# A change to a kernel

A Trainium2 kernel in Tile. Each change is traced through the code before it is run; then its result is given, and at the end why.

## The inputs

From the reference program:

~~~python
D_MODEL = 1024
BATCH = 1
SEQ = 512
DEPTH = 2
N_EVEN = (DEPTH + 1) // 2
N_ODD = DEPTH // 2
D_FF = 2816
RMS_EPS = 1e-6
ROPE_THETA = 10000.0
GLA_HEADS = 4
GLA_DK = 64
GLA_DV = 128
GLA_GATE_RANK = 16
GLA_GATE_TAU = 16.0
GLA_CHUNK = 64
POOL_WINDOWS = (2, 4, 8, 16)
POOL_GROUPS = 4
POOL_GROUP_DIM = 128
POOL_DIM = POOL_GROUPS * POOL_GROUP_DIM
ATT_HEADS = 8
ATT_KV_HEADS = 2
ATT_HEAD_DIM = 128
IDX_HEADS = 4
IDX_DIM = 64
TOPK_MAX = 256
Q_BLOCK = 128
EVEN_SIZES = (GLA_HEADS * GLA_DK, GLA_HEADS * GLA_DK, GLA_HEADS * GLA_DV, GLA_HEADS * GLA_DV, GLA_GATE_RANK, POOL_DIM)
EVEN_IN = sum(EVEN_SIZES)
EVEN_SPLITS = tuple(int(s) for s in np.cumsum(EVEN_SIZES)[:-1])
EVEN_MIX = GLA_HEADS * GLA_DV + POOL_DIM
ODD_SIZES = (ATT_HEADS * ATT_HEAD_DIM, ATT_KV_HEADS * ATT_HEAD_DIM, ATT_KV_HEADS * ATT_HEAD_DIM, IDX_HEADS * IDX_DIM, IDX_DIM, IDX_HEADS)
ODD_IN = sum(ODD_SIZES)
ODD_SPLITS = tuple(int(s) for s in np.cumsum(ODD_SIZES)[:-1])
def setup_inputs(seed: int = 0) -> dict:
    key = jax.random.key(seed)
    ks = jax.random.split(key, 20)
    f32 = jnp.float32
    def nrm(k, shape, scale):
        return jax.random.normal(k, shape, f32) * scale
    def gain(k, shape):
        return 1.0 + 0.02 * jax.random.normal(k, shape, f32)
    x = jax.random.normal(ks[0], (BATCH, SEQ, D_MODEL), f32)
    positions = jnp.broadcast_to(jnp.arange(SEQ, dtype=jnp.int32)[None, :], (BATCH, SEQ)).astype(jnp.int32)
    return {
        "x": x,
        "positions": positions,
        "ffn1_norm": gain(ks[1], (DEPTH, D_MODEL)),
        "ffn1_wi": nrm(ks[2], (DEPTH, D_MODEL, 2 * D_FF), D_MODEL ** -0.5),
        "ffn1_wo": nrm(ks[3], (DEPTH, D_FF, D_MODEL), D_FF ** -0.5),
        "mix_norm": gain(ks[4], (DEPTH, D_MODEL)),
        "ffn2_norm": gain(ks[5], (DEPTH, D_MODEL)),
        "ffn2_wi": nrm(ks[6], (DEPTH, D_MODEL, 2 * D_FF), D_MODEL ** -0.5),
        "ffn2_wo": nrm(ks[7], (DEPTH, D_FF, D_MODEL), D_FF ** -0.5),
        "even_w_in": nrm(ks[8], (N_EVEN, D_MODEL, EVEN_IN), D_MODEL ** -0.5),
        "gla_gate_w": nrm(ks[9], (N_EVEN, GLA_GATE_RANK, GLA_HEADS * GLA_DK), GLA_GATE_RANK ** -0.5),
        "gla_gate_b": nrm(ks[10], (N_EVEN, GLA_HEADS * GLA_DK), 0.1),
        "gla_out_norm": gain(ks[11], (N_EVEN, GLA_HEADS * GLA_DV)),
        "pool_w": nrm(ks[12], (N_EVEN, POOL_GROUPS, POOL_GROUP_DIM, POOL_GROUP_DIM), POOL_GROUP_DIM ** -0.5),
        "pool_scale": gain(ks[13], (N_EVEN, POOL_DIM)),
        "even_w_out": nrm(ks[14], (N_EVEN, EVEN_MIX, D_MODEL), EVEN_MIX ** -0.5),
        "odd_w_in": nrm(ks[15], (N_ODD, D_MODEL, ODD_IN), D_MODEL ** -0.5),
        "odd_w_out": nrm(ks[16], (N_ODD, ODD_MIX, D_MODEL), ODD_MIX ** -0.5),
        "final_norm": gain(ks[17], (D_MODEL,)),
    }
def setup_inputs(seed=0):
    import zlib
    import numpy as np
    out = dict(_drawn_inputs(seed))
    spreads = {}
    factors = {'ffn1_norm': 3.321,
     'ffn2_norm': 12.792,
     'gla_gate_b': 2.713,
     'gla_out_norm': 69.184,
     'pool_scale': 48.109,
     'final_norm': 23.562,
     'odd_w_in': 4.149,
     'odd_w_out': 4.071}
    for name, (base, spread) in spreads.items():
        noise = np.random.default_rng([zlib.crc32(name.encode()), seed]).standard_normal(out[name].shape)
        drawn = base * np.exp(spread * noise) if base else spread * noise
        out[name] = __import__('jax').numpy.asarray(drawn.astype(out[name].dtype))
    for name, factor in factors.items():
        out[name] = (out[name] * factor).astype(out[name].dtype)
    return out
~~~

## The kernel

This version passes the check below. Parts that the changes do not touch are left out, as marked.

~~~python
import math
from contextlib import ExitStack
import numpy as np
import concourse.bass as bass
import concourse.tile as tile
from concourse import mybir
from concourse._compat import with_exitstack
F32 = mybir.dt.float32
F32R = mybir.dt.float32r
I32 = mybir.dt.int32
U8 = mybir.dt.uint8
AF = mybir.ActivationFunctionType
ALU = mybir.AluOpType
P = 128
S = 512
D = 1024
KD = D // P
DFF = 2816
NF = DFF // P
HF = NF // 2
WRAW = 2
EPS = 1e-6
NEG_FILL = -3.0e38
NEG_TAKEN = -3.4e38
NEG_BIAS = -1.0e30
LEVELS = (64, 32, 16, 8, 4, 2)
WINDOWS = (2, 4, 8, 16)
MAGIC = 12582912.0
def _parts(value, bits):
    out, r = [], value
    for b in bits:
        q = 2.0 ** (math.floor(math.log2(abs(r))) - b + 1)
        p = math.floor(r / q) * q if b < 24 else r
        out.append(float(np.float32(p)))
        r -= out[-1]
    return out
TWO_PI = 2.0 * math.pi
BIG = TWO_PI * 4096.0
BIG_PARTS = _parts(BIG, (7, 7, 8, 24))
PI_PARTS = _parts(TWO_PI, (10, 10, 24))
C_GAIN = {"f1_0": 0, "mix_0": 8, "f2_0": 16, "f1_1": 24, "mix_1": 32, "f2_1": 40, "fin": 48}
C_GB = 56
C_ON = 58
C_PS = 62
C_INVA = 66
C_INVI = 67
C_SGNA = 68
C_SGNI = 69
C_CNT = 70
NCST = 86
@with_exitstack
def trunk(ctx, tc, xT, pos, wi, wo, wev, walr, gw, pw, wevo, wod, wodx, wodo, cst, cident, cperm, cscan, clev, ccaus,
          out):
    nc = tc.nc
    V, A, G, T = nc.vector, nc.scalar, nc.gpsimd, nc.tensor
    ctx.enter_context(tc.manual_schedule())
    const = ctx.enter_context(tc.tile_pool(name="const", bufs=1))
    wpool = ctx.enter_context(tc.tile_pool(name="wpool", bufs=2))
    hgpool = ctx.enter_context(tc.tile_pool(name="hgpool", bufs=1))
    small = ctx.enter_context(tc.tile_pool(name="small", bufs=2))
    psum = ctx.enter_context(tc.tile_pool(name="psum", bufs=8, space=bass.MemoryType.PSUM))
    nps = [0]
    def bank(name="ps"):
        nps[0] += 1
        return psum.tile([P, S], F32, tag="ps", name=f"{name}{nps[0]}")
    chunks = []
    def ffn_chunks(i):
        for half in range(2):
            chunks.extend((wi[i, half * HF + f], V) for f in range(HF))
            chunks.extend((wo[i, half, c, :, 0:min(16, KD * HF - 16 * c) * P], V) for c in range(6))
    ffn_chunks(0)
    EVEN0 = len(chunks)
    chunks.append((walr, V))
    chunks.extend((wev[c], G if c else V) for c in range(8))
    chunks.extend((wevo[c], V if c > 1 else G) for c in range(4))
    ffn_chunks(1)
    ffn_chunks(2)
    chunks.append((wod[0], V))
    chunks.append((wodx, V))
    chunks.extend((wod[c], G) for c in (1, 6, 2, 3, 4, 5))
    chunks.extend((wodo[c], V if c > 1 else G) for c in range(4))
    ffn_chunks(3)
    halved = {1, EVEN0 + 1}
    raws, parts = {}, {}
    at = {"load": 0, "split": 0, "use": 0}
    def w_tile():
        c = at["load"]
        raws[c] = wpool.tile([P, 2048], F32, tag="wraw", name=f"wr{c}", bufs=WRAW)
        at["load"] += 1
        return raws[c]
    def w_load():
        if at["load"] < len(chunks):
            src = chunks[at["load"]][0]
            nc.sync.dma_start(w_tile()[:, 0:src.shape[-1]], src)
    def w_split(pieces=None, before=None):
        c = at["split"]
        if c >= len(chunks):
            return
        at["split"] += 1
        src, eng = chunks[c]
        hi = wpool.tile([P, 2048], F32R, tag="whi", name=f"wh{c}")
        lo = wpool.tile([P, 2048], F32R, tag="wlo", name=f"wl{c}")
        raw = raws.pop(c)
        parts[c] = (hi, lo)
        if pieces is None:
            n = src.shape[-1] // (2 if c in halved else 1)
            pieces = [(p, p + n) for p in range(0, src.shape[-1], n)]
        for n, (p0, p1) in enumerate(pieces):
            if before is not None:
                before(n)
            A.activation(hi[:, p0:p1], raw[:, p0:p1], AF.Copy)
            eng.tensor_tensor(lo[:, p0:p1], raw[:, p0:p1], hi[:, p0:p1], op=ALU.subtract)
        w_load()
    def w_get():
        at["use"] += 1
        return parts.pop(at["use"] - 1)
    def mm3(ps, st, mv, start, stop):
        T.matmul(ps, st[0], mv[0], start=start, stop=False)
        T.matmul(ps, st[0], mv[1], start=False, stop=False)
        T.matmul(ps, st[1], mv[0], start=False, stop=stop)
    def col(pair, a, b):
        return pair[0][:, a:b], pair[1][:, a:b]
    h = []
    for m in range(KD):
        h.append(const.tile([P, S], F32, name=f"h{m}"))
    hg = [None] * KD
    acc = const.tile([P, S], F32, name="acc")
    R = const.tile([P, S], F32, name="R")
    rcol = const.tile([P, 4], F32, name="rcol")
    cs = const.tile([P, NCST], F32, name="cs")
    ident = const.tile([P, P], F32, name="ident")
    ones = const.tile([P, 2], F32, name="ones")
    dummy = const.tile([P, 1], F32, name="dummy")
    G.memset(ones[:, 0:1], 1.0 / D)
    G.memset(ones[:, 1:2], 1.0 / P)
    G.memset(dummy, 1.0)
    eps = const.tile([P, 1], F32, name="eps")
    G.memset(eps, EPS)
    def table(func):
        A.activation(dummy, dummy, func)
    def rsqrt_cols(dst, ms, n, name):
        m_ = small.tile([P, n], F32, tag="rs_m", name=f"{name}_m")
        V.tensor_scalar(m_, ms, EPS, None, op0=ALU.add)
        s_ = small.tile([P, n], F32, tag="rs_s", name=f"{name}_s")
        A.activation(s_, ms, AF.Sqrt, bias=eps)
        r_ = small.tile([P, n], F32, tag="rs_r", name=f"{name}_r")
        V.reciprocal(r_, s_)
        t_ = small.tile([P, n], F32, tag="rs_t", name=f"{name}_t")
        V.tensor_tensor(t_, r_, r_, op=ALU.mult)
        V.tensor_tensor(t_, t_, m_, op=ALU.mult)
        V.tensor_scalar(t_, t_, -0.5, 1.5, op0=ALU.mult, op1=ALU.add)
        V.tensor_tensor(dst, r_, t_, op=ALU.mult)
    def spread(ps, cols, js=range(4)):
        for j in js:
            T.matmul(ps[:, j * P:(j + 1) * P], cols[:, j:j + 1].to_broadcast([P, P]), ident,
                     start=True, stop=True)
    def post(m, gain):
        gc = cs[:, C_GAIN[gain] + m:C_GAIN[gain] + m + 1]
        hi = hgpool.tile([P, S], F32R, tag=f"hgh{m}", name=f"hgh{m}_{gain}")
        lo = hgpool.tile([P, S], F32R, tag=f"hgl{m}", name=f"hgl{m}_{gain}")
        A.activation(hi, h[m], AF.Copy, scale=gc)
        V.scalar_tensor_tensor(lo, h[m], gc, hi, op0=ALU.mult, op1=ALU.subtract)
        hg[m] = (hi, lo)
    def squares(m, eng=None, a=0, b=S):
        if m == 0:
            A.activation(acc[:, a:b], h[m][:, a:b], AF.Square)
        else:
            sq = small.tile([P, S], F32, tag="sq", name=f"sq{m}")
            A.activation(sq[:, a:b], h[m][:, a:b], AF.Square)
            (eng or G).tensor_tensor(acc[:, a:b], acc[:, a:b], sq[:, a:b], op=ALU.add)
    def norm_a(js=range(4), more=None):
        if more is not None:
            a, b = js[0] * P, js[-1] * P + P
            V.tensor_tensor(acc[:, a:b], acc[:, a:b], more[:, a:b], op=ALU.add)
        st = bank("st")
        for j in js:
            T.matmul(st[:, j:j + 1], acc[:, j * P:(j + 1) * P], ones[:, 0:1], start=True, stop=True)
        a, b = js[0], js[-1] + 1
        rsqrt_cols(rcol[:, a:b], st[:, a:b], b - a, "n")
    def norm_b():
        rb = bank("rb")
        spread(rb, rcol)
        A.activation(R, rb, AF.Copy)
    bg = []
    def bg_step():
        if bg:
            bg.pop(0)()
    def ffn(i, next_gain):
        with tc.tile_pool(name=f"ffn{i}", bufs=1) as fp, tc.tile_pool(name=f"ffnt{i}", bufs=3) as ft:
            def evac(f, gp, up):
                g1 = ft.tile([P, S], F32, tag="g1", name=f"g1_{f}")
                V.tensor_tensor(g1, gp, R, op=ALU.mult)
                A.activation(g1, g1, AF.Silu)
                u1 = ft.tile([P, S], F32, tag="u1", name=f"u1_{f}")
                V.tensor_tensor(u1, up, R, op=ALU.mult)
                V.tensor_tensor(u1, g1, u1, op=ALU.mult)
                hi = fp.tile([P, S], F32R, tag=f"acth{f % HF}", name=f"acth{f}")
                lo = fp.tile([P, S], F32R, tag=f"actl{f % HF}", name=f"actl{f}")
                A.activation(hi, u1, AF.Copy)
                V.tensor_tensor(lo, u1, hi, op=ALU.subtract)
                return hi, lo
            last_ffn = next_gain is None
            if last_ffn:
                y = ft.tile([P, KD, S], F32, tag="y", name="y", bufs=1)
            for half in range(2):
                act, waiting = [], []
                for f in range(half * HF, (half + 1) * HF):
                    w = w_get()
                    gp, up = bank("g"), bank("u")
                    order = [(k, s) for s in range(2) for k in range(KD)]
                    if f == 0:
                        order = [(k, s) for k in range(KD) for s in range(2)]
                    for n, (k, s) in enumerate(order):
                        if f == 1 and n == KD:
                            if i == 0:
                                norm_a()
                                table(AF.Silu)
                            else:
                                norm_b()
                        mm3((gp, up)[s], col(w, k * 256 + s * P, k * 256 + (s + 1) * P), hg[k], k == 0, k == KD - 1)
                    waiting.append((f, gp, up))
                    if f == 0:
                        if i > 0:
                            norm_a()
                            table(AF.Silu)
                    else:
                        if f == 1 and i == 0:
                            norm_b()
                        for x in waiting:
                            act.append(evac(*x))
                        waiting = []
                    w_split()
                    bg_step()
                    bg_step()
# ... lines 235 to 237 left out
                def out_block(ps, m, f, a, b):
                    n = m * HF + f
                    w = wcur[n // 16]
                    mm3(ps[:, a:b], col(w, (n % 16) * P, (n % 16 + 1) * P), (act[f][0][:, a:b], act[f][1][:, a:b]),
                        f == 0, f == HF - 1)
                wcur = {}
                last = half == 1 and next_gain is None
                for m in range(KD - 2 if last else KD):
                    ps = bank("o")
                    for f in range(HF):
                        n = m * HF + f
                        if n % 16 == 0:
                            wcur[n // 16] = w_get()
                        out_block(ps, m, f, 0, S)
                        if n % 16 == 15:
                            w_split()
                            bg_step()
                    V.scalar_tensor_tensor(h[m], ps, 0.5, h[m], op0=ALU.mult, op1=ALU.add)
                    if half == 1:
                        if next_gain is not None:
                            post(m, next_gain)
                        else:
                            A.activation(y[:, m, :], h[m], AF.Copy, scale=cs[:, C_GAIN["fin"] + m:C_GAIN["fin"] + m + 1])
                        squares(m, V if m == KD - 1 else G)
                    if m == KD - 1:
                        w_split()
                        bg_step()
                if last:
                    for c in (4, 5):
                        if c not in wcur:
                            wcur[c] = w_get()
                    pso = [bank("o"), bank("o")]
                    sq7 = small.tile([P, S], F32, tag="sq", name="sq7")
                    def piece(m, a, b, middle=None):
# ... lines 272 to 277 left out
                        if m < KD - 1:
                            squares(m, V, a, b)
                        else:
                            A.activation(sq7[:, a:b], h[m][:, a:b], AF.Square)
                        A.activation(y[:, m, a:b], h[m][:, a:b], AF.Copy,
                                     scale=cs[:, C_GAIN["fin"] + m:C_GAIN["fin"] + m + 1])
                    def final(a, b, pool_m):
                        rb = bank("rb")
                        spread(rb, rcol, range(a // P, b // P))
                        A.activation(R[:, a:b], rb[:, a:b], AF.Copy)
                        for m in range(KD):
                            if m in pool_m:
                                G.tensor_tensor(y[:, m, a:b], y[:, m, a:b], R[:, a:b], op=ALU.mult)
                            else:
                                V.tensor_tensor(y[:, m, a:b], y[:, m, a:b], rb[:, a:b], op=ALU.mult)
                            if m % 4 == 3:
                                nc.sync.dma_start(out[:, m - 3:m + 1, a:b], y[:, m - 3:m + 1, a:b])
# ... lines 295 to 300 left out
    def proj(w, half, fill=()):
        ps = bank("pj")
        fill = list(fill)
        per = -(-len(fill) // KD)
        for k in range(KD):
            mm3(ps, col(w, k * 256 + half * P, k * 256 + (half + 1) * P), hg[k], k == 0, k == KD - 1)
            for x in fill[k * per:(k + 1) * per]:
                x()
        return ps
    def two_banks(name):
        return bank(name + "a"), bank(name + "b")
    def even_mixer():
        with tc.tile_pool(name="ev", bufs=1) as ev, tc.tile_pool(name="evt", bufs=2) as et:
            scan_m = ev.tile([P, S], F32, tag="scan_m", name="scan_m")
            nc.sync.dma_start(scan_m, cscan)
            lev_m = ev.tile([P, len(LEVELS) * 64], U8, name="lev_m")
            lev_f = et.tile([P, len(LEVELS) * 64], F32, tag="dk", name="lev_f")
            nc.sync.dma_start(lev_f, clev)
            gw_sb = ev.tile([16, 256], F32, name="gw_sb")
            nc.sync.dma_start(gw_sb, gw)
            pw_sb = ev.tile([P, 4 * P], F32, name="pw_sb")
            nc.sync.dma_start(pw_sb, pw)
            kb = []
            for i in range(3):
                t = ev.tile([P, 2 * S], F32, tag=f"kb{i}", name=f"kb{i}")
# ... lines 326 to 328 left out
            for i in range(2):
                t = ev.tile([P, 2 * S], F32, name=f"qb{i}")
# ... lines 331 to 333 left out
            heads2 = ev.tile([P, 2], F32, name="heads2")
# ... lines 335 to 337 left out
            alr = ev.tile([16, S], F32, tag="alr", name="alr")
            k_sb = ev.tile([P, 2 * S], F32, name="k_sb")
            q_sb = ev.tile([P, 2 * S], F32, name="q_sb")
            v_sb = ev.tile([P, 4 * S], F32, name="v_sb")
            b = ev.tile([P, 2 * S], F32, name="b")
            az = ev.tile([P, 2 * S], F32, tag="ke", name="az")
            mn = ev.tile([P, 2 * S], F32, tag="qe", name="mn")
            def half_(x, t):
                return x[:, t * S:(t + 1) * S]
            wa = w_get()
            pa = bank("a")
            for k in range(KD):
                mm3(pa, col(wa, k * P, (k + 1) * P), hg[k], k == 0, k == KD - 1)
            w_split()
            wk = w_get()
            pk = [proj(wk, 0)]
            norm_a()
            table(AF.Exp)
            pk.append(proj(wk, 1))
            w_split()
            norm_b()
            wq = w_get()
            V.tensor_tensor(alr, pa[:16, :], R[:16, :], op=ALU.mult)
            pq = [proj(wq, 0)]
# ... lines 362 to 368 left out
            pq.append(proj(wq, 1))
            w_split()
            for t in range(2):
                gb = cs[:, C_GB + t:C_GB + t + 1]
# ... lines 373 to 382 left out
            SD = ev.tile([P, 16 * P], F32, name="SD")
            lev, dkq = {}, {}
            def lev_a(li):
                B = LEVELS[li]
# ... lines 387 to 389 left out
                dk = et.tile([P, 2 * S], F32, tag="dk", name=f"dk{li}")
# ... lines 391 to 397 left out
            def lev_b(li):
                B = LEVELS[li]
                hf = B // 2
                lo = lev[li]
                V.tensor_tensor(kb[li % 3].rearrange("p (n c) -> p n c", c=B)[:, :, 0:hf],
                                k_sb.rearrange("p (n c) -> p n c", c=B)[:, :, 0:hf], lo, op=ALU.mult)
                qv = qbuf[li % 2].rearrange("p (a h n c) -> p a h n c", a=8, h=2, c=hf)
                for hh in range(2):
                    r = slice(64 * hh, 64 * hh + 64)
                    V.tensor_tensor(qv[r, :, hh], q_sb[r].rearrange("p (a n c) -> p a n c", a=8, c=B)[:, :, :, hf:B],
                                    dkq[li][r].rearrange("p (a n c) -> p a n c", a=8, c=hf), op=ALU.mult)
            def lev_mm(li):
                pl = two_banks("lv")
                kt_, qt_ = kb[li % 3], qbuf[li % 2]
                lev[li] = pl
                def one(n):
                    T.matmul(pl[n // 4][:, (n % 4) * P:(n % 4 + 1) * P], kt_[:, n * P:(n + 1) * P], qt_[:, n * P:(n + 1) * P],
                             start=True, stop=True)
                return [lambda n=n: one(n) for n in range(8)]
            def lev_merge(li):
                B = LEVELS[li]
                hf = B // 2
                pl = lev[li]
                mk = lev_m[:, li * 64:(li + 1) * 64].rearrange("p (n c) -> p n c", c=hf)[:, None, :, :].to_broadcast(
                    [P, 8, P // B, hf])
                for t in range(2):
                    V.copy_predicated(
                        SD[:, t * 1024:(t + 1) * 1024].rearrange("p (a n c) -> p a n c", a=8, c=B)[:, :, :, hf:B],
                        mk, pl[t].rearrange("p (a n c) -> p a n c", a=8, c=hf))
            qk = ev.tile([P, 2 * S], F32, tag="ke", name="qk")
            pd = bank("dg")
            def diag():
                def one(n):
                    T.matmul(pd[:, 2 * n:2 * n + 2], qk[:, n * P:(n + 1) * P], heads2, start=True, stop=True)
                return [lambda n=n: one(n) for n in range(8)]
            def diag_merge():
                V.tensor_tensor(SD.rearrange("p (a c) -> p a c", c=P), ident[:, None, :].to_broadcast([P, 16, P]),
                                pd[:, 0:16, None].to_broadcast([P, 16, P]), op=ALU.mult)
# ... lines 436 to 438 left out
            def v_mm(w, kh, j, fill=()):
                per = -(-len(fill) // 4)
                for k in range(4):
                    mm3(pv[j], col(hg[kh * 4 + k], j * P, (j + 1) * P), col(w, k * S, (k + 1) * S),
                        kh == 0 and k == 0, kh == 1 and k == 3)
                    for x in fill[k * per:(k + 1) * per]:
                        x()
            wv = w_get()
            for j in range(4):
                v_mm(wv, 0, j)
            V.tensor_tensor(qk, q_sb, k_sb, op=ALU.mult)
            lev_a(0)
            lev_b(0)
            lev_a(1)
            w_split()
            wv = w_get()
            def v_out(j):
                A.activation(half_(v_sb, j), pv[j], AF.Copy, scale=rcol[:, j:j + 1])
            v_mm(wv, 1, 0, diag())
            lev_b(1)
            lev_a(2)
            v_out(0)
            diag_merge()
            v_mm(wv, 1, 1, lev_mm(0))
            lev_a(3)
            lev_b(2)
            v_out(1)
            v_mm(wv, 1, 2, lev_mm(1))
            lev_merge(0)
            lev_b(3)
            lev_a(4)
            v_out(2)
            v_mm(wv, 1, 3, lev_mm(2))
            lev_merge(1)
            lev_b(4)
            lev_a(5)
            v_out(3)
            w_split()
            pm, pps = [], []
            def pool_mm(gi, wt, fill):
                return proj(wt, gi % 2, fill)
            def pool_a(gi, pu):
                up_ = et.tile([P, 16 + S], F32, tag="upad", name=f"upad{gi}")
                G.memset(up_[:, 0:16], 0.0)
                V.tensor_tensor(up_[:, 16:], pu, R, op=ALU.mult)
                return up_
            def pool_b(gi, up_):
                w = WINDOWS[gi]
                cur, sh = up_, 1
                while sh < w:
                    nx = et.tile([P, 16 + S], F32, tag=f"pool{sh in (1, 4)}", name=f"pl{gi}_{sh}", bufs=1)
# ... lines 490 to 492 left out
                pp = ev.tile([P, S], F32, tag=f"pp{gi}", name=f"pp{gi}")
# ... lines 494 to 496 left out
                pps.append(pp)
            wt = w_get()
            pu0 = pool_mm(0, wt, lev_mm(3))
            lev_merge(2)
# ... lines 501 to 503 left out
            up0 = pool_a(0, pu0)
            w_split()
            pool_b(0, up0)
            aa = ev.tile([P, 32], F32, name="aa")
# ... lines 508 to 513 left out
            ae = ev.tile([P, 32], F32, name="ae")
# ... lines 515 to 517 left out
            ke = ev.tile([P, 2 * S], F32, tag="ke", name="ke")
            qe = ev.tile([P, 2 * S], F32, tag="qe", name="qe")
# ... lines 520 to 525 left out
            V.tensor_tensor(ke, ke, k_sb, op=ALU.mult)
            wt = w_get()
            pu2 = pool_mm(2, wt, lev_mm(5))
            lev_merge(4)
# ... lines 530 to 533 left out
            up2 = pool_a(2, pu2)
            w_split()
            up3 = pool_a(3, pu3)
            p1 = two_banks("n1")
            def near(hh, t, j):
                r = slice(64 * hh, 64 * hh + 64)
                T.matmul(p1[hh][0:64, t * 256 + j * 64:t * 256 + j * 64 + 64],
                         ke[r, t * S + 2 * j * 64:t * S + 2 * j * 64 + 64],
                         qe[r, t * S + (2 * j + 1) * 64:t * S + (2 * j + 2) * 64], start=True, stop=True)
            nears = [lambda hh=hh, t=t, j=j: near(hh, t, j) for hh in range(2) for t in range(2) for j in range(4)]
            sdv = SD.rearrange("p (a c) -> p a c", c=P)
            def near_out():
                for hh in range(2):
                    A.activation(sdv[0:64, hh:16:2, 64:128],
                                 p1[hh][0:64, :].rearrange("p (a c) -> p a c", c=64), AF.Copy)
# ... lines 549 to 551 left out
            for t in range(2):
                fk = ev.tile([P, 2 * S], F32, tag=f"kb{t}", name=f"far{t}")
# ... lines 554 to 569 left out
                def two(hh, j):
                    r = slice(64 * hh, 64 * hh + 64)
                    T.matmul(p2[hh][:, j * P:(j + 1) * P], far[("k2a", "k2b")[j], t][r], far[("q2a", "q2b")[j], t][r],
                             start=True, stop=True)
                def five(hh, j):
                    r = slice(64 * hh, 64 * hh + 64)
                    T.matmul(p5[hh][:, j * 256:(j + 1) * 256], far["k5", t][r, j * P:(j + 1) * P],
                             far["q5", t][r], start=True, stop=True)
                return [lambda x=x, hh=hh, j=j: x(hh, j) for x in (two, five) for hh in range(2) for j in range(2)]
            for hd in range(4):
                if hd % 2 == 0:
                    wt = w_get()
                pg = proj(wt, hd % 2, nears if hd == 0 else far_mm(0) if hd == 3 else ())
                if hd == 0:
                    near_out()
                sg = ev.tile([P, S], F32, name=f"sgate{hd}")
# ... lines 586 to 588 left out
                if hd % 2 == 1:
                    w_split()
            table(AF.Sqrt)
            SA, SB = [], []
            for a_ in range(4):
                SA.append(hgpool.tile([P, S], F32, tag=f"hgl{a_}", name=f"SA{a_}"))
                SB.append(hgpool.tile([P, 256], F32, tag=f"hgh{a_ + 4}", name=f"SB{a_}"))
            def far_out(t):
                p2, p5 = pf[t]
                for hh in range(2):
                    a_ = hh * 2 + t
                    A.activation(SA[a_][:, 0:128], p2[hh][:, 0:128], AF.Copy)
                    V.tensor_copy(SA[a_][:, 384:512], p2[hh][:, 128:256])
                    A.activation(SA[a_][:, 128:384], p5[hh][:, 0:256], AF.Copy)
                    V.tensor_copy(SB[a_], p5[hh][:, 256:512])
            far_out(0)
            for gi in range(4):
# ... lines 606 to 608 left out
                hi = ev.tile([P, S], F32R, tag=("alr", "scan_m", "mixph2", "mixph3")[gi], name=f"mixph{gi}")
                lo = ev.tile([P, S], F32R, tag=f"pp{gi}", name=f"mixpl{gi}")
# ... lines 611 to 618 left out
            def head(hd):
                hi = (hd % 2) * 2 + hd // 2
                po = bank("oh")
                def sd(j):
                    a_ = (hd // 2 * 4 + j) * 2 + hd % 2
                    return SD[:, a_ * P:(a_ + 1) * P]
                def vs(j):
                    return v_sb[:, j * S + hd * P:j * S + (hd + 1) * P]
# ... lines 627 to 632 left out
                sq = small.tile([P, S], F32, tag="sq", name=f"osq{hd}")
                A.activation(sq, po, AF.Square)
                sqs.append(sq)
                V.scalar_tensor_tensor(sgs[hd], po, cs[:, C_ON + hd:C_ON + hd + 1], sgs[hd], op0=ALU.mult, op1=ALU.mult)
            def head_stat(hd):
                for j in range(4):
                    T.matmul(stat[:, hd * 4 + j:hd * 4 + j + 1], sqs[hd][:, j * P:(j + 1) * P], ones[:, 1:2],
                             start=True, stop=True)
# ... lines 641 to 648 left out
            def eo_pool(m):
                if m % 2 == 0:
                    wts[m // 2] = w_get()
                peo[m] = bank("eo")
                for n in range(4, 8):
                    c0 = (m % 2) * 1024 + n * P
                    mm3(peo[m], col(wts[m // 2], c0, c0 + P), pm[n - 4], n == 4, False)
            eo_pool(0)
            head_stat(3)
            orr = ev.tile([P, 16], F32, name="orr")
# ... lines 659 to 662 left out
            for hd in range(4):
# ... lines 664 to 666 left out
                hl = ev.tile([P, 2 * S], F32R, tag=("kb0", "kb1", "kb2", "ke")[hd], name=f"mixo{hd}")
# ... lines 668 to 671 left out
            for m in range(KD):
# ... lines 673 to 679 left out
                if m % 2 == 1:
                    w_split()
                squares(m, V if m == KD - 1 else G)
    tabs = {}
    def rope_tables(rp, rt):
        pi_ = rt.tile([P, S], I32, name="pos_i")
        nc.sync.dma_start(pi_, bass.AP(tensor=pos.tensor, offset=pos.offset, ap=[[0, P], [1, S]]))
        pf = rt.tile([P, S], F32, name="pos_f")
        bg.append(lambda: V.tensor_copy(pf, pi_))
        halfpi = rt.tile([P, 1], F32, name="halfpi")
        V.memset(halfpi, math.pi / 2)
        def one(nm, ci, cg):
            co = rp.tile([P, S], F32, tag=f"cos{nm}", name=f"cos{nm}")
            si = rp.tile([P, S], F32, tag=f"sin{nm}", name=f"sin{nm}")
            tabs[nm] = (co, si)
            r = rt.tile([P, S], F32, name=f"ang{nm}")
            n = rt.tile([P, S], F32, name=f"turn{nm}")
            s_ = rt.tile([P, S], F32, name=f"hs{nm}")
            bg.append(lambda: V.tensor_scalar(r, pf, cs[:, ci:ci + 1], None, op0=ALU.mult))
            def turns(unit):
                V.tensor_scalar(n, r, 1.0 / unit, MAGIC, op0=ALU.mult, op1=ALU.add)
                V.tensor_scalar(n, n, -MAGIC, None, op0=ALU.add)
            def less(c):
                V.scalar_tensor_tensor(r, n, -c, r, op0=ALU.mult, op1=ALU.add)
            for unit, pts in ((BIG, BIG_PARTS), (TWO_PI, PI_PARTS)):
                bg.append(lambda unit=unit: turns(unit))
                for c in pts:
                    bg.append(lambda c=c: less(c))
            def sines():
                A.activation(s_, r, AF.Sin, scale=0.5)
                A.activation(r, r, AF.Abs)
                A.activation(n, r, AF.Sin, scale=-0.5, bias=halfpi)
            bg.append(sines)
            def outs():
                V.scalar_tensor_tensor(si, n, cs[:, cg:cg + 1], s_, op0=ALU.mult, op1=ALU.mult)
                A.activation(s_, s_, AF.Square)
                V.tensor_scalar(co, s_, -2.0, 1.0, op0=ALU.mult, op1=ALU.add)
            bg.append(outs)
        one("i", C_INVI, C_SGNI)
        one("a", C_INVA, C_SGNA)
    def odd_mixer():
        with tc.tile_pool(name="od", bufs=1) as od, tc.tile_pool(name="odt", bufs=2) as ot:
            caus = od.tile([P, P], F32, name="caus")
            nc.sync.dma_start(caus, ccaus)
            qki = od.tile([P, 4 * S], F32, tag="x8", name="qki")
            qi = [qki[:, 0:S], qki[:, S:2 * S]]
            ki = qki[:, 2 * S:3 * S]
            perm = qki[:, 3 * S:3 * S + 3 * P]
            nc.sync.dma_start(perm, cperm)
            def tmp(tag, bufs, name):
                return ot.tile([P, S], F32, tag=tag, name=name, bufs=bufs)
            def part(ps, w, half, ks, width=256):
                for k in ks:
                    c0 = k * width + half * P
                    mm3(ps, col(w, c0, c0 + P), hg[k], k == 0, k == KD - 1)
            lo_k, hi_k = range(4), range(4, 8)
            wqi = w_get()
            pqi = [proj(wqi, 0)]
            norm_a()
            qx = [tmp("pr", 8, "qx0")]
            A.activation(qx[0], pqi[0], AF.Copy)
            pqi.append(proj(wqi, 1))
            qx.append(tmp("pr", 8, "qx1"))
            A.activation(qx[1], pqi[1], AF.Copy)
            w_split()
            pqs = [bank("qs")]
            T.matmul(pqs[0], perm[:, 0:P], qx[0], start=True, stop=True)
            norm_b()
            cosi, sini = tabs["i"]
            cosa, sina = tabs["a"]
            V.tensor_tensor(cosi, cosi, R, op=ALU.mult)
            V.tensor_tensor(sini, sini, R, op=ALU.mult)
            G.tensor_tensor(sina, sina, R, op=ALU.mult)
            def rope_i(dst, x, xs):
                m2 = tmp("pth", 4, "m2")
                V.tensor_tensor(dst, x, cosi, op=ALU.mult)
                V.tensor_tensor(m2, xs, sini, op=ALU.mult)
                V.tensor_tensor(dst, dst, m2, op=ALU.add)
            wx = w_get()
            pki = bank("ki")
            part(pki, wx, 0, lo_k, P)
            pqs.append(bank("qs"))
            T.matmul(pqs[1], perm[:, 0:P], qx[1], start=True, stop=True)
            part(pki, wx, 0, hi_k, P)
            rope_i(qi[0], qx[0], pqs[0])
            rope_i(qi[1], qx[1], pqs[1])
            V.tensor_tensor(cosa, cosa, R, op=ALU.mult)
            kx = tmp("pr", 8, "kx")
            A.activation(kx[0:68], pki[0:68], AF.Copy)
            table(AF.Exp)
            w_split()
            sums = []
            def rope_sums(eng=G):
                for dst, xs in sums:
                    eng.tensor_tensor(dst, dst, xs, op=ALU.add)
                sums.clear()
            def rope_a(dst, ps):
                xs = tmp("pth", 4, "xs")
                A.activation(xs[0:64], ps[64:128], AF.Copy)
                A.activation(xs[64:128], ps[0:64], AF.Copy)
                V.tensor_tensor(dst, ps, cosa, op=ALU.mult)
                G.tensor_tensor(xs, xs, sina, op=ALU.mult)
                sums.append((dst, xs))
            kr, qr = [], []
            wt = w_get()
            pk0 = bank("pj")
            part(pk0, wt, 0, lo_k)
            pkd, pks = bank("kd"), bank("ks")
            T.matmul(pkd, perm[0:64, P:2 * P], kx[0:64], start=True, stop=True)
            T.matmul(pks, perm[0:64, 2 * P:3 * P], kx[0:64], start=True, stop=True)
            pwi = bank("wi")
            for j in range(4):
                T.transpose(pwi[:, j * 4:j * 4 + 4], kx[64:68, j * P:(j + 1) * P], ident[64:68, 64:68])
            part(pk0, wt, 0, hi_k)
            rope_i(ki, pkd, pks)
            wiS = od.tile([P, 16], F32, name="wiS")
            for j in range(4):
                V.tensor_scalar(wiS[:, j * 4:j * 4 + 4], pwi[:, j * 4:j * 4 + 4], rcol[:, j:j + 1], 0.0625,
                                op0=ALU.mult, op1=ALU.mult)
            kr.append(rp.tile([P, S], F32, tag="cosi", name="kr0"))
            kr.append(rp.tile([P, S], F32, tag="sini", name="kr1"))
            rope_a(kr[0], pk0)
            isc = {}
            def index(j):
                n = (j + 1) * P
                sc = od.tile([P, n], F32, name=f"isc{j}")
                for hd in range(4):
                    r = slice(64 * (hd % 2), 64 * (hd % 2) + 64)
                    pl = bank("lg")
                    T.matmul(pl[:, 0:n], qi[hd // 2][r, j * P:(j + 1) * P], ki[r, 0:n], start=True, stop=True)
                    rl = tmp("pr", 8, f"rl{j}_{hd}")
                    A.activation(rl[:, 0:n], pl[:, 0:n], AF.Relu)
                    wc = wiS[:, j * 4 + hd:j * 4 + hd + 1]
                    if hd == 0:
                        V.tensor_scalar(sc, rl[:, 0:n], wc, 0.0, op0=ALU.mult, op1=ALU.add)
                    else:
                        V.scalar_tensor_tensor(sc, rl[:, 0:n], wc, sc, op0=ALU.mult, op1=ALU.add)
                G.affine_select(sc[:, j * P:n], sc[:, j * P:n], pattern=[[-1, P]], compare_op=ALU.is_ge,
                                fill=NEG_FILL, base=0, channel_multiplier=1)
                isc[j] = sc
            def choose(js):
                m8s = {}
                for j in js:
                    m8s[j] = ot.tile([P, 8], F32, tag=f"m8{j}", name=f"m8_{j}_{len(rounds)}")
                    V.max(m8s[j], isc[j])
                for j in js:
                    V.match_replace(out=isc[j], in_to_replace=m8s[j], in_values=isc[j], imm_value=NEG_TAKEN)
            for j in (1, 2, 3):
                index(j)
            rounds = [(1, 3)] * 8 + [(1, 2)] * 8 + [(2, 3)] * 8
            def choose_some(n):
                for _ in range(min(n, len(rounds))):
                    choose(rounds.pop(0))
            bias = {0: caus}
            ovh, ovl = [], []
            for g in range(2):
                t = od.tile([P, 4 * S], F32R, tag=("x8", "oTh1")[g], name=f"oTh{g}")
                ovh.append(t.rearrange("p (a c) -> p a c", c=S))
                t = od.tile([P, 4 * S], F32R, name=f"oTl{g}")
                ovl.append(t.rearrange("p (a c) -> p a c", c=S))
            probs = {}
            def scores(j, g):
                n = (j + 1) * P
                prs = []
                for r in range(4):
                    hd = g * 4 + r
                    ps = bank("sc")
                    T.matmul(ps[:, 0:n], qr[hd][:, j * P:(j + 1) * P], kr[g][:, 0:n], start=True, stop=True)
                    per = (4, 2, 1, 1)[j]
                    if r % per == 0:
                        both = tmp("pr", 8, f"pr{j}_{hd}")
                    pr = both[:, (r % per) * n:(r % per + 1) * n]
                    mx = ot.tile([P, 1], F32, tag="mx", name=f"mx{j}_{hd}", bufs=4)
                    V.tensor_tensor_reduce(out=pr[:, 0:n], in0=ps[:, 0:n], in1=bias[j], op0=ALU.add, op1=ALU.min,
                                           scale=-(P ** -0.5), scalar=3.0e38, accum_out=mx)
                    sm = ot.tile([P, 1], F32, tag="sm", name=f"sm{j}_{hd}", bufs=8)
                    A.activation(pr[:, 0:n], pr[:, 0:n], AF.Exp, scale=-1.0, bias=mx, accum_out=sm)
                    prs.append((pr, sm))
                for pr, sm in prs:
                    V.reciprocal(sm, sm)
                    if j < 2:
                        A.activation(pr[:, 0:n], pr[:, 0:n], AF.Copy, scale=sm)
                    else:
                        G.tensor_scalar(pr[:, 0:n], pr[:, 0:n], sm, 0.0, op0=ALU.mult, op1=ALU.add)
                probs[j, g] = [x[0] for x in prs]
            ptbs = {}
            def turn(j, g):
                prs = probs.pop((j, g))
                ptbs[j, g] = []
                for s_ in range(j + 1):
                    pt = bank("pt")
                    for r in range(4):
                        T.transpose(pt[:, r * P:(r + 1) * P], prs[r][:, s_ * P:(s_ + 1) * P], ident)
                    ph = ot.tile([P, S], F32R, tag="pth", name=f"pth{j}_{g}_{s_}", bufs=4)
                    pl = ot.tile([P, S], F32R, tag="ptl", name=f"ptl{j}_{g}_{s_}", bufs=4)
                    A.activation(ph, pt, AF.Copy)
                    V.tensor_tensor(pl, pt, ph, op=ALU.subtract)
                    ptbs[j, g].append((ph, pl))
            def values(j, g):
                pts = ptbs.pop((j, g))
                po = bank("po")
                for s_ in range(j + 1):
                    mm3(po, col(v_sb, s_ * 256 + g * P, s_ * 256 + (g + 1) * P), pts[s_], s_ == 0, s_ == j)
                oh = ovh[g][:, :, j * P:(j + 1) * P]
                pov = po.rearrange("p (a c) -> p a c", c=P)
                A.activation(oh, pov, AF.Copy)
                V.tensor_tensor(ovl[g][:, :, j * P:(j + 1) * P], pov, oh, op=ALU.subtract)
            v_sb = (od.tile([P, 4 * 256], F32R, name="v_hi"), od.tile([P, 4 * 256], F32R, name="v_lo"))
            def v_tile(j):
                ps = bank("v")
                for k in range(KD):
                    mm3(ps[:, 0:256], col(hg[k], j * P, (j + 1) * P), col(wv, k * 256, (k + 1) * 256),
                        k == 0, k == KD - 1)
                hi, lo = col(v_sb, j * 256, (j + 1) * 256)
                A.activation(hi, ps[:, 0:256], AF.Copy, scale=rcol[:, j:j + 1])
                V.scalar_tensor_tensor(lo, ps[:, 0:256], rcol[:, j:j + 1], hi, op0=ALU.mult, op1=ALU.subtract)
            wts, pso = {}, {}
            def oo(m, a, b_):
                if m % 2 == 0 and m // 2 not in wts:
                    wts[m // 2] = w_get()
                if (m, a) not in pso:
                    pso[m, a] = bank("oo")
                for k in range(KD):
                    mm3(pso[m, a][:, a:b_], col(wts[m // 2], (m % 2) * 1024 + k * P, (m % 2) * 1024 + (k + 1) * P),
                        (ovh[k // 4][:, k % 4, a:b_], ovl[k // 4][:, k % 4, a:b_]), k == 0, k == KD - 1)
                V.tensor_tensor(h[m][:, a:b_], pso[m, a][:, a:b_], h[m][:, a:b_], op=ALU.add)
            pk1 = proj(wt, 1)
            choose_some(3)
            rope_a(kr[1], pk1)
            rope_sums()
            w_split()
            wv = w_get()
            for j in range(4):
                v_tile(j)
                choose_some(2 if j == 3 else 1)
            w_split()
            def make_bias(j):
                G.tensor_scalar(isc[j], isc[j], NEG_TAKEN, NEG_BIAS, op0=ALU.is_gt, op1=ALU.mult)
                bias[j] = isc[j]
            after = {3: [(make_bias, 1)], 5: [(scores, 0, 0)], 6: [(turn, 0, 0), (scores, 1, 0), (make_bias, 2), (make_bias, 3)],
                     7: [(values, 0, 0), (turn, 1, 0)]}
            for t in range(8):
                if t % 2 == 0:
                    wt = w_get()
                ps = proj(wt, t % 2)
                qr.append(od.tile([P, S], F32, name=f"qr{t}"))
                rope_a(qr[t], ps)
                choose_some(3 if t < 2 else 2)
                if t % 2 == 1:
                    rope_sums(V if t in (3, 7) else G)
                    w_split()
                for fn, *args in after.get(t, ()):
                    fn(*args)
            for fn, *args in ((scores, 2, 0), (values, 1, 0), (scores, 0, 1), (scores, 1, 1), (turn, 2, 0), (turn, 0, 1), (values, 2, 0), (turn, 1, 1), (values, 0, 1),
                              (values, 1, 1), (scores, 3, 0), (oo, 0, 0, 256), (scores, 2, 1),
                              (turn, 3, 0), (oo, 1, 0, 256), (values, 3, 0), (scores, 3, 1),
                              (turn, 2, 1), (oo, 2, 0, 256), (values, 2, 1), (turn, 3, 1),
                              (oo, 3, 0, 256), (values, 3, 1)):
                fn(*args)
            for m in range(KD):
                if m < 4:
                    oo(m, 256, 512)
                else:
                    oo(m, 0, 512)
                post(m, "f2_1")
                if m % 2 == 1:
                    w_split()
                squares(m, V if m == KD - 1 else G)
    V.memset(R, 0.0)
    nc.sync.dma_start(h[0], xT[:, 0, :])
    nc.sync.dma_start(cs, cst)
    raw0 = w_tile()
    first = [(0, 256), (256, 512), (512, 1024), (1024, 1536), (1536, 2048)]
    for n, (p0, p1) in enumerate(first):
        nc.sync.dma_start(raw0[:, p0:p1], chunks[0][0][:, p0:p1])
        for m in ((1,), (2,), (3, 4), (5, 6), (7,))[n]:
            nc.sync.dma_start(h[m], xT[:, m, :])
    w_load()
    nc.sync.dma_start(ident, cident)
    warm = bank("warm")
    for n in range(3):
        T.matmul(warm, R[:, 0:P], R, start=n == 0, stop=n == 2)
    w_split(first, lambda n: [post(m, "f1_0") for m in ((0,), (1,), (2, 3), (4, 5), (6, 7))[n]])
    table(AF.Sqrt)
    w_split()
    for m in range(KD):
        squares(m, V)
    ffn(0, "mix_0")
    even_mixer()
    rp = ctx.enter_context(tc.tile_pool(name="rope", bufs=1))
    with tc.tile_pool(name="ropet", bufs=1) as rt:
        rope_tables(rp, rt)
        ffn(1, "f1_1")
    assert not bg
    ffn(2, "mix_1")
    odd_mixer()
    ffn(3, None)
def _cols(v):
    return np.asarray(v).reshape(-1, P).T
def _ktile(w):
    k = w.shape[0] // P
    return np.ascontiguousarray(w.reshape(k, P, -1).transpose(1, 0, 2).reshape(P, -1))
def _constants():
    f = np.float32
    c = np.zeros((P, NCST), f)
    inva = (10000.0 ** (-np.arange(0, 128, 2) / 128)).astype(f)
    invi = (10000.0 ** (-np.arange(0, 64, 2) / 64)).astype(f)
    p = np.arange(P)
    c[:, C_INVA] = inva[p % 64]
    c[:, C_INVI] = invi[p % 32]
    c[:, C_SGNA] = np.where(p % 128 < 64, -2, 2)
    c[:, C_SGNI] = np.where(p % 64 < 32, -2, 2)
    c[:, C_CNT:C_CNT + 16] = (1.0 / np.arange(1, 17)).astype(f)[None]
    scan = np.ones((P, S), f)
    scan[:, ::64] = 0
    lev = np.zeros((P, len(LEVELS), 64), f)
    for li, B in enumerate(LEVELS):
        hf = B // 2
        m = (p[:, None] // B == np.arange(P // B)[None]) & (p[:, None] % B < hf)
        lev[:, li] = np.repeat(m[:, :, None], hf, 2).reshape(P, 64)
    caus = np.where(np.arange(P)[None] <= p[:, None], 0, NEG_BIAS).astype(f)
    e = np.eye(P, dtype=f)
    swap = p + np.where(p % 64 < 32, 32, -32)
    perm = np.concatenate([e[:, swap], e[:, p % 64], e[:, swap % 64]], 1)
    return c, e, np.ascontiguousarray(perm), scan, lev.reshape(P, -1), caus
def _layout(i):
    i = {k: np.asarray(v) for k, v in i.items()}
    a = {}
    a["xT"] = np.ascontiguousarray(i["x"][0].T.reshape(KD, P, S).transpose(1, 0, 2))
    a["pos"] = np.ascontiguousarray(i["positions"][0])
    wis, wos = [], []
    for l in range(2):
        for n in ("ffn1", "ffn2"):
            w = i[n + "_wi"][l].reshape(KD, P, 2, NF, P)
            wis.append(w.transpose(3, 1, 0, 2, 4).reshape(NF, P, 2048))
            w = i[n + "_wo"][l].reshape(2, HF, P, KD, P)
# ... lines 1016 to 1029 left out
    def outw(w):
        t = w.reshape(KD, P, 4, 2, P).transpose(2, 1, 3, 0, 4)
        return np.ascontiguousarray(t.reshape(4, P, 2048))
    a["wevo"] = outw(i["even_w_out"][0])
    w = i["odd_w_in"][0]
    a["wod"] = np.stack([_ktile(w[:, 1536:1792]), _ktile(w[:, 1024:1280])]
                        + [_ktile(w[:, 256 * t:256 * t + 256]) for t in range(4)] + [_ktile(w[:, 1280:1536])])
    a["wodx"] = _ktile(np.pad(w[:, 1792:1860], ((0, 0), (0, P - 68))))
# ... lines 1038 to 1049 left out
_ORDER = ["xT", "pos", "wi", "wo", "wev", "walr", "gw", "pw", "wevo", "wod", "wodx", "wodo",
          "cst", "cident", "cperm", "cscan", "clev", "ccaus"]
def kernel(**inputs):
# ... lines 1053 to 1055 left out
    lay = _layout(inputs)
    arrays, args = {}, []
    for name in _ORDER:
        a = np.ascontiguousarray(lay[name])
        arrays[f"in_{name}_dram"] = a
        args.append(nc.dram_tensor(f"in_{name}_dram", a.shape, mybir.dt.from_np(a.dtype), kind="ExternalInput").ap())
    o = nc.dram_tensor("out_0_dram", (P, KD, S), F32, kind="ExternalOutput").ap()
    with tile.TileContext(nc) as tc:
        trunk(tc, *args, o)
    r = _run(nc, [arrays], core_ids=[0])
    y = r.results[0]["out_0_dram"]
    return np.ascontiguousarray(y.transpose(2, 1, 0).reshape(1, S, D))
~~~

## The check

Each version is built for the chip and then run in the instruction-level simulator with its race detector on. The run must end, and the outputs must be finite and agree with the reference within bounds. A version can fail by a data race, a semaphore race, a deadlock, NaN or inf, wrong values, a read of memory that it has not written, or a refusal by the build. The simulator fills memory that was never written with NaN and refuses most reads of bytes that still belong to an earlier tile. Tile gives a tile its slot at its first write; tiles of one tag take their slots in the order in which the code first writes them, while other ready work may be reordered; a deadlock over slots is found when the kernel is built.

## Change 1, to the kernel above

~~~diff
--- before.py
+++ after.py
@@ -77,7 +77,7 @@
     ffn_chunks(2)
     chunks.append((wod[0], V))
     chunks.append((wodx, V))
-    chunks.extend((wod[c], G) for c in (1, 6, 2, 3, 4, 5))
+    chunks.extend((wod[c], V if c == 6 else G) for c in range(1, 7))
     chunks.extend((wodo[c], V if c > 1 else G) for c in range(4))
     ffn_chunks(3)
     halved = {1, EVEN0 + 1}
@@ -908,33 +908,29 @@
             rope_a(kr[1], pk1)
             rope_sums()
             w_split()
-            wv = w_get()
-            for j in range(4):
-                v_tile(j)
-                choose_some(2 if j == 3 else 1)
-            w_split()
             def make_bias(j):
                 G.tensor_scalar(isc[j], isc[j], NEG_TAKEN, NEG_BIAS, op0=ALU.is_gt, op1=ALU.mult)
                 bias[j] = isc[j]
-            after = {3: [(make_bias, 1)], 5: [(scores, 0, 0)], 6: [(turn, 0, 0), (scores, 1, 0), (make_bias, 2), (make_bias, 3)],
-                     7: [(values, 0, 0), (turn, 1, 0)]}
+            after = {4: [(scores, 0, 0)], 5: [(turn, 0, 0), (make_bias, 1)], 6: [(scores, 1, 0)], 7: [(turn, 1, 0)]}
             for t in range(8):
                 if t % 2 == 0:
                     wt = w_get()
                 ps = proj(wt, t % 2)
                 qr.append(od.tile([P, S], F32, name=f"qr{t}"))
                 rope_a(qr[t], ps)
-                choose_some(3 if t < 2 else 2)
+                for fn, *args in after.get(t, ()):
+                    fn(*args)
+                choose_some((3, 3, 3, 2, 2, 2, 2, 2)[t])
                 if t % 2 == 1:
                     rope_sums(V if t in (3, 7) else G)
                     w_split()
-                for fn, *args in after.get(t, ()):
-                    fn(*args)
-            for fn, *args in ((scores, 2, 0), (values, 1, 0), (scores, 0, 1), (scores, 1, 1), (turn, 2, 0), (turn, 0, 1), (values, 2, 0), (turn, 1, 1), (values, 0, 1),
-                              (values, 1, 1), (scores, 3, 0), (oo, 0, 0, 256), (scores, 2, 1),
-                              (turn, 3, 0), (oo, 1, 0, 256), (values, 3, 0), (scores, 3, 1),
-                              (turn, 2, 1), (oo, 2, 0, 256), (values, 2, 1), (turn, 3, 1),
-                              (oo, 3, 0, 256), (values, 3, 1)):
+            wv = w_get()
+            for fn, *args in ((v_tile, 0), (choose_some, 2), (make_bias, 2), (make_bias, 3), (v_tile, 1), (scores, 0, 1), (scores, 1, 1),
+                              (v_tile, 2), (values, 0, 0), (turn, 0, 1), (scores, 2, 0), (v_tile, 3), (values, 1, 0), (turn, 1, 1),
+                              (values, 0, 1), (scores, 2, 1), (turn, 2, 0), (values, 1, 1),
+                              (scores, 3, 0), (values, 2, 0), (oo, 0, 0, 256), (turn, 2, 1), (scores, 3, 1),
+                              (oo, 1, 0, 256), (w_split,), (values, 2, 1), (turn, 3, 0), (oo, 2, 0, 256), (values, 3, 0),
+                              (oo, 3, 0, 256), (turn, 3, 1), (values, 3, 1)):
                 fn(*args)
             for m in range(KD):
                 if m < 4:
~~~

### Trace

**Step 1. The diff.**
- Hunk 1: the `chunks` order becomes wod 1..6, with chunk 6 split on `V`. It touches tags `wraw`, `whi` and `wlo`.
- Hunk 2a: the early `wv`, `v_tile` and `w_split` block is removed. It touches weights, banks, `v_hi`/`v_lo` and `choose_some` counts.
- Hunk 2b: `after` is rewritten, and its calls now run before `choose_some` and `rope_sums`. It touches `isc`, `bias`, `qr`, and tags `pr`, `pth` and `ptl`.
- Hunk 2c: the tail tuple interleaves `v_tile`, `choose_some`, `make_bias`, `(w_split,)`, scores, turns and values.

**Step 2. Do the chunks still match their uses?** `_layout` stacks wod as 0 = columns 1536:1792, 1 = columns 1024:1280, 2..5 = the four q pairs, 6 = columns 1280:1536. The new gets are `wqi` (0), `wx`, `wt` (1), four `wt` at t = 0, 2, 4, 6 (2..5), then `wv` (6). The order 1..6 agrees. Each load reads its own source, so nothing is crossed.

**Step 3. Weight slots.** Two chunks are always split ahead. The split at t=5 makes chunk 6, and the split at t=7 makes wodo[0]. `oo(0)` and `oo(1)` use wodo[0]. Then `(w_split,)`, called with no arguments, splits wodo[1] into the `wv` slot, whose last readers are in `v_tile(3)`, already issued. `oo(2)` gets wodo[1]. In the final loop m=1 splits wodo[2] and m=3 splits wodo[3]. The number of splits is unchanged, so the later ffn is aligned. Moving chunk 6 to `V` keeps the same legal SBUF subtract.

**Step 4. Selection rounds.** There are 24 rounds, and `isc[1]` is complete after 16. Before the loop 3 are done. The totals after each t are 6, 9, 12, 14, 16, 18, 20, 22. `make_bias(1)` at t=5 runs ahead of that trip's choose, with 16 done: complete. The tuple's `choose_some, 2` reaches 24 before `make_bias(2)` and `make_bias(3)`. `scores(1,0)` at t=6 has `bias[1]`, and `scores(2,0)` has `bias[2]`. The values are right.

**Step 5. Are the q heads complete before scores?** `rope_a` leaves `dst` without its second term until `rope_sums`. `scores(0,0)` at t=4 reads `qr[0..3]`, summed by `V` at t=3, and `kr[0]`, summed before the loop. `scores(0,1)` reads `qr[4..7]` after the sums of t=5 and t=7. In traced order this is correct.

**Step 6. v rows.** `values(0,0)` needs v block 0, `values(1,0)` blocks 0 and 1, and `values(2,0)` blocks 0 to 2. `v_tile(0..2)` precede `values(0,0)`, and `v_tile(3)` precedes `values(1,0)`. All reads are of written bytes.

**Step 7. Tag `pr`, 8 slots.** The scores take 1, 2, 4 and 4 tiles for j = 0..3. `(0,0)` is turned at t=5 and `(1,0)` at t=7. In the tail, `(0,1)` and `(1,1)` hold 3. `turn(0,1)` leaves 2, `scores(2,0)` makes 6, `turn(1,1)` leaves 4, `scores(2,1)` makes 8, and `turn(2,0)` leaves 4. `scores(3,0)` makes 8, `turn(2,1)` leaves 4, and `scores(3,1)` makes 8. It fits.

**Step 8. Tag `pth`, 4 slots: is there room at t=7?** It serves `xs` in `rope_a`, `ph` in `turn` and, before the loop, `m2` in `rope_i`. An `xs` lives until `rope_sums`, and a `ph` lives until `values`.
- t=4: xs4.
- t=5: xs5, then `turn(0,0)` writes ph00, three live. `rope_sums` on `G` frees xs4 and xs5, leaving ph00.
- t=6: xs6, two live. `scores(1,0)` takes none.
- t=7: xs7, three live. `turn(1,0)` has s_=0 and 1: the first ph makes four, the second would be a fifth.

In the earlier order `rope_sums` at t=7 and `values(0,0)` both preceded `turn(1,0)`, so three slots were free.

**Step 9. Can anything free a slot for that fifth tile?** `A.activation(ph, pt, AF.Copy)` for s_=1 needs one. The holders and their last readers are:
- xs6 and xs7: `eng.tensor_tensor(dst, dst, xs, op=ALU.add)` with eng = `V` at t=7. On `V` it is traced after `V.tensor_tensor(pl, pt, ph, op=ALU.subtract)` of the same turn, which needs the unwritten ph.
- ph00: `values(0,0)` on `T`. Ahead of it on `T` are `v_tile(0)`, `v_tile(1)`, `scores(0,1)` and `scores(1,1)`. `scores(0,1)` at r=2 reads `qr[6]`, whose sum is that blocked `V` add. `T` stops before `values(0,0)`.
- ph for s_=0 of `turn(1,0)`: read by `values(1,0)`, later still.

Thus A waits for a slot, V waits for A, T waits for V, and each slot's release lies behind one of them. The Trainium skill's PSUM page describes the ScalarE and VectorE queues as strict FIFO, and says matmuls start and complete in program order, so nothing steps past once the streams are in this order.

**Step 10. Could the builder reorder out of it?** Hoisting the ready t=7 `V` adds before the turn would free xs6 and xs7. The kernel enters `tc.manual_schedule()`, whose name implies the written order per engine. Its implementation is not printed, so this escape remains uncertain.

**Step 11. The other turns.** `turn(2,0)` comes with both ph of (1,1) live, so its third tile is again a fifth. Here `values(1,1)` follows on `T` directly after the transposes and reads written tiles, so `T` can free a slot while A waits; a spare bank for `po` suffices. That is a stall and not a cycle. `turn(2,1)` follows `values(2,0)` and holds 3. `turn(3,0)` follows `values(2,1)` and holds 4. `turn(3,1)` follows `values(3,0)` and holds 4.

**Step 12. Weighing.** Weights, rounds, sums and v rows hold. The fault met first is the fifth `pth` tile in `turn(1,0)` at t=7, with its releases behind the blocked `V` and `T` instructions. With written order kept, the build should find a slot deadlock.

Verdict before the run: it deadlocks (chance of passing: 9 in 100).

### Result

The version deadlocked.

~~~text
DeadlockException: Deadlock detected!
Tile wr125_8861 (needed by I-8862, InstDMACopy from kernel.py::94) is waiting for a slot of tag 'wraw' of pool 'wpool' (bufs=2); all of that tag's slots are held by wr123_8578, wr124_8715.
Tile pth1_0_1_8839 (needed by I-8841, InstActivation from kernel.py::875) is waiting for a slot of tag 'pth' of pool 'odt' (bufs=4); all of that tag's slots are held by pth0_0_0_8692, pth1_0_0_8830, xs_8743, xs_8820.
If the tiles on a line above must be live at the same time, raise bufs= for their tag or give some of them another tag.
  line 1059, in kernel: with tile.TileContext(nc) as tc:
~~~

## Trying a fix

Steps 8 and 9 found it: `pth1_0_1` is the fifth tile, `xs_8743` and `xs_8820` are xs6 and xs7. `wr125` waits behind the t=7 split on A. `turn(1,0)` must follow the `V` sums; step 11's fifth tile is mended too.

~~~diff
--- before.py
+++ after.py
@@ -912,5 +912,5 @@
                 G.tensor_scalar(isc[j], isc[j], NEG_TAKEN, NEG_BIAS, op0=ALU.is_gt, op1=ALU.mult)
                 bias[j] = isc[j]
-            after = {4: [(scores, 0, 0)], 5: [(turn, 0, 0), (make_bias, 1)], 6: [(scores, 1, 0)], 7: [(turn, 1, 0)]}
+            after = {4: [(scores, 0, 0)], 5: [(turn, 0, 0), (make_bias, 1)], 6: [(scores, 1, 0)]}
             for t in range(8):
                 if t % 2 == 0:
@@ -926,7 +926,7 @@
                     w_split()
             wv = w_get()
-            for fn, *args in ((v_tile, 0), (choose_some, 2), (make_bias, 2), (make_bias, 3), (v_tile, 1), (scores, 0, 1), (scores, 1, 1),
+            for fn, *args in ((turn, 1, 0), (v_tile, 0), (choose_some, 2), (make_bias, 2), (make_bias, 3), (v_tile, 1), (scores, 0, 1), (scores, 1, 1),
                               (v_tile, 2), (values, 0, 0), (turn, 0, 1), (scores, 2, 0), (v_tile, 3), (values, 1, 0), (turn, 1, 1),
-                              (values, 0, 1), (scores, 2, 1), (turn, 2, 0), (values, 1, 1),
+                              (values, 0, 1), (scores, 2, 1), (values, 1, 1), (turn, 2, 0),
                               (scores, 3, 0), (values, 2, 0), (oo, 0, 0, 256), (turn, 2, 1), (scores, 3, 1),
                               (oo, 1, 0, 256), (w_split,), (values, 2, 1), (turn, 3, 0), (oo, 2, 0, 256), (values, 3, 0),
~~~

After the t=7 sums only ph00 holds a `pth` slot, so `turn(1,0)` makes three. `turn(0,1)` and `turn(1,1)` then peak at three, `turn(2,0)` starts from none, and the j=3 turns reach exactly four. `ptl` follows the same counts, and `pr` still peaks at eight. Weight order and selection rounds are unchanged. The remaining risk is a second cycle, through PSUM banks or a left-out line, that the first deadlock hid; it looks small. Chance of passing: 88 in 100.

The patched version passed the check.

The run confirms that `turn(1, 0)` passes once it follows the t=7 sums; the patched version was not run on a chip. The patch cures the slot cycle and keeps the change's order apart from its two moves, giving up `turn(1, 0)` inside trip t=7, ahead of that trip's choose. Moving `(values, 1, 1)` ahead of `(turn, 2, 0)` costs that turn's place before those values.

## Why change 1 failed

What decides the case is that a tile takes its slot at its first write, that tiles of one tag are first written in the order of the code, and that under `tc.manual_schedule()` each engine keeps its written order, so a write waits for a release that the written order may have put behind it. The check's own text gives the part of this rule that concerns the slots. The earlier order was protected because `rope_sums` and `values(0, 0)` stood ahead of `turn(1, 0)`; either one alone would have left the two slots that this turn takes.

On a chip. The build stops while the instructions are being ordered, so no program exists and nothing reaches a chip.

The trace in hindsight. The forecast was right; steps 8 and 9 decided it.

Step 8 is false in "so three slots were free": in the earlier order `rope_sums` freed both `xs` and `values(0, 0)` freed the one `ph`, so all four were free.

Step 3 is false in "Two chunks are always split ahead": when `oo(0)` takes wodo[0], nothing further is split until `(w_split,)`.

Step 5 is false in "reads `qr[0..3]`, summed by `V` at t=3": `rope_sums` clears its list at every odd t, so `qr[0]` and `qr[1]` were summed on `G` at t=1, and only `qr[2]` and `qr[3]` on `V` at t=3. All four are still complete before `scores(0, 0)`.

Step 9 leaves `v_tile(2)` out of its list of what stands ahead of `values(0, 0)` on `T`; the cycle is the same.

Step 10 left open, as a guess from a name, whether the builder would hoist the adds; the result settles that it did not.

Step 11 reads `turn(2, 0)` as a stall and not a cycle; the first fault stopped the build, and the patched version moves `values(1, 1)` ahead of that turn.

To carry over. When turns or other slot takers are moved ahead of the step that releases a shared tag, count that tag's live tiles at each write, and follow each holder's last reader to see whether it is queued behind the waiting write, directly or through the queues of other engines.
